# A change to a kernel

A Trainium2 kernel in raw Bass. Each change is traced through the code before it is run; then its result is given, and at the end why.

## The inputs

From the reference program:

~~~python
D_MODEL = 1024
BATCH = 1
SEQ = 256
DEPTH = 2
GRID_W = 64
CTX_LEN = 256
EPS = 1e-6
F32 = jnp.float32
MLA_HEADS = 4
MLA_Q_RANK = 256
MLA_KV_RANK = 128
MLA_NOPE = 64
MLA_ROPE = 32
MLA_V = 64
MLA_QK = MLA_NOPE + MLA_ROPE
Q_BLOCK = 128
ROPE_BASE = 10000.0
HG_HEADS = 4
HG_DK = 64
HG_DV = 64
ML_HEADS = 4
ML_DK = 64
ML_DV = 64
RT_HEADS = 4
RT_DK = 64
RT_DV = 64
CHUNK = 64
N_BRANCH = 4
BRANCH_W = 256
D_FF = 4 * D_MODEL
IN_SIZES = (
    MLA_Q_RANK, MLA_KV_RANK, MLA_ROPE,
    HG_HEADS * HG_DK, HG_HEADS * HG_DV, HG_HEADS * HG_DK, HG_HEADS * HG_DK, HG_HEADS * HG_DV,
    ML_HEADS * ML_DK, ML_HEADS * ML_DK, ML_HEADS * ML_DV, ML_HEADS * ML_DV, 4 * ML_HEADS,
    RT_HEADS * RT_DK, RT_HEADS * RT_DK, RT_HEADS * RT_DV, RT_HEADS * RT_DV,
    N_BRANCH * D_MODEL,
)
IN_WIDTH = sum(IN_SIZES)
kernel_name = 'hybrid_mla_hgrn2_mlstm_retention_dit'
~~~

The reference program's inputs, by name, type and shape:

~~~text
x: float32 [1, 256, 1024]
c: float32 [1, 1024]
ctx: float32 [1, 256, 1024]
c_ctx: float32 [1024]
w_mod: float32 [2, 1024, 6144]
b_mod: float32 [2, 6144]
norm1_g: float32 [2, 1024]
norm2_g: float32 [2, 1024]
w_in: float32 [2, 1024, 7856]
mla_qa_g: float32 [2, 256]
mla_kva_g: float32 [2, 128]
w_uq: float32 [2, 256, 384]
w_ukv: float32 [2, 128, 512]
mla_qn_g: float32 [2, 96]
mla_kn_g: float32 [2, 96]
hg_lb_raw: float32 [2, 256]
hg_norm_g: float32 [2, 64]
ml_gate_b: float32 [2, 16]
ml_norm_g: float32 [2, 64]
rt_decay_logit: float32 [2, 2, 4]
rt_norm_g: float32 [2, 64]
w_branch: float32 [2, 4, 256, 1024]
w_out: float32 [2, 1024, 1024]
w_ff1: float32 [2, 1024, 4096]
w_ff2: float32 [2, 4096, 1024]
~~~

## The kernel

This version passes the check below. Parts that the changes do not touch are left out, as marked.

~~~python
from contextlib import ExitStack
import concourse.bass as bass
from concourse import mybir
ALU = mybir.AluOpType
ACT = mybir.ActivationFunctionType
F32 = mybir.dt.float32
F32R = mybir.dt.float32r
BF16 = mybir.dt.bfloat16
U16 = mybir.dt.uint16
AX_X = mybir.AxisListType.X
P = 128
D = 1024
# ... lines 13 to 25 left out
MERGES = [(l, n, m) for l in range(DEPTH) for n in (2 - 1, 2, 3, 0) for m in range(KD)]
SLOTS = 3
SLOT = KD * 256 + 2 * 256
IN_COLS = {
    "ql": (0, 256), "kv": (256, 384), "kr": (384, 416),
    "hq": (416, 672), "hv": (672, 928), "hff": (928, 1184), "hfb": (1184, 1440), "hg": (1440, 1696),
    "mq": (1696, 1952), "mk": (1952, 2208), "mv": (2208, 2464), "mo": (2464, 2720), "mg": (2720, 2736),
# ... lines 33 to 36 left out
FILL = {
    0: [("hg", 0), ("hg", 1)],
    1: [("mq", 0)], 2: [("mq", 1)], 4: [("mk", 0)], 8: [("mk", 1)],
    16: [("mv", 0), ("mv", 1)], 32: [("mv", 2), ("mv", 3)], 64: [("mo", 0)],
    128: [("mo", 1)],
# ... lines 42 to 49 left out
    def at(self, event):
        return self.sem, self.reached.get(event, 1)
# ... lines 52 to 80 left out
PARTED = [("in", n) for n in ("hff", "hfb", "hv", "hg", "mq", "mk", "mv", "mo", "rq", "rk", "rv", "rg")]
# ... lines 82 to 87 left out
def in_parts(l, n):
    return n != ML or l == 0
def part_key(l, part):
    return (part[0], l) + part[1:]
def part_product(l, part):
    kind, j = part[0], part[-1]
    if kind == "in":
        return j, l, 3 if j in VALUES else 1
    return ("wo", l, 2 * j + 1) if kind == "out" else ("gt", l, part[1], 2 * j + 1)
# ... lines 97 to 106 left out
def ff_product(l, f, j=1):
    kind, _, b, *half = ff_block(l, f)
    return ("f1", l, 2 * b + j) if kind == "ff1" else ("f2", l, b, half[0])
def gate_blocks(l, n, js=range(4)):
    return [key for j in js for key in [("gate", l, n, j)] + extra(l, "gate", (n, j))]
def weight_plan():
    plan = []
    for l in range(DEPTH):
        for n in ("hff", "hfb", "hq", "hv", "hg", "mq", "mk", "mv", "mo", "rq", "rk", "rv", "rg"):
# ... lines 116 to 143 left out
def build(nc, io, reached):
    with ExitStack() as ctx:
# ... lines 146 to 157 left out
        SG = sb("SG", 3 * T)[:, :].rearrange("p (a t) -> p a t", a=3)
# ... lines 159 to 174 left out
        with ExitStack() as shared:
            H, OUT, ACC, arena, X, ring, crow = [shared.enter_context(nc.sbuf_tensor(name, [P, units * T + PADDED.get(name, 0)], F32))
                                  for name, units in (("H", KD), ("OUT", 4), ("ACC", KD), ("arena", 45), ("X", KD),
                                                      ("ring", SLOTS * SLOT // T), ("crow", 4))]
        parts = ctx.enter_context(nc.sbuf_tensor("parts", [P, (3 * KD + 4 + 45 + SLOTS * SLOT // T + 4) * T + sum(PADDED.values())], F32R))
# ... lines 180 to 183 left out
        X = X[:, PADDED["X"]:].rearrange("p (k t) -> p k t", k=KD)
# ... lines 185 to 246 left out
        def branch_before(n, j):
            i = PARTED.index(("gate", n, j)) - 2
            before = PARTED[i]
            return before[1:] if before[0] == "gate" else None
# ... lines 251 to 356 left out
        s_ml = signal("mixer_low")
# ... lines 358 to 368 left out
        new_last = {}
# ... lines 370 to 373 left out
        def sources(key):
            kind, l = key[0], key[1]
            if kind == "mod" and key[1:] in MIXER_DOTS + DOTS:
                n = (MIXER_DOTS + DOTS).index(key[1:])
                return [(0, 2048, io["w_mod_rows"][:, n * 2048:(n + 1) * 2048])]
            if kind == "mod":
                return [(0, 2048, io["w_mod"][:, key[2] * 2048:(key[2] + 1) * 2048])]
            if kind == "in":
                a, b = IN_COLS[key[2]]
                main = [(0, KD * (b - a), io["w_in"][l, :, KD * a:KD * b])]
                if key[2] != "mo":
# ... lines 385 to 388 left out
            if kind == "gate":
# ... lines 390 to 393 left out
            if kind == "up":
                return [(0, 768, io["w_uq"][l]), (768, 1280, io["w_ukv"][l])]
            if kind == "out":
                return [(0, 2048, io["w_out"][l, :, key[2] * 2048:(key[2] + 1) * 2048])]
            if kind == "ff1":
# ... lines 399 to 403 left out
        for n, key in enumerate(plan):
            slot_count[n % SLOTS] += 16 * len(sources(key))
            ready.append(slot_count[n % SLOTS])
        def weights(pe, key, cols=None):
            n = place[key]
            pe.wait_ge(loaded[n % SLOTS].sem, ready[n])
            return ring[:, (n % SLOTS) * SLOT:(n % SLOTS + 1) * SLOT]
        FW, BW = slice(0, 64), slice(64, P)
        def bank_of(name):
            return PS[banks.get(name, 0)]
        def read(eng, name):
            eng.wait_ge(*product.at(name))
            return bank_of(name)
        def freed(name, sig, event):
            new_frees[name] = (sig, event)
        def lgam(l, d, h):
            return sm[:, 8 * l + 4 * d + h:8 * l + 4 * d + h + 1]
        def quad(h):
            return slice(32 * h, 32 * h + 32)
        def first_key(t):
            return t // 2 * 2
        block = ctx.enter_context(nc.Block())
        @block.tensor
        def _(pe):
            turn = [0]
            holder = {}
            def bank(name, fixed=None):
                b = ROTATING + fixed if fixed is not None else turn[0] % ROTATING
                turn[0] += fixed is None
                before = holder.get(b)
                if before is not None and frees:
                    sig, event = frees[before]
                    pe.wait_ge(*signals[sig].at(event))
                holder[b] = name
                new_banks[name] = b
                return PS[b]
            def dense(name, w, cols, rhs, kt, n, m=P):
                ps = bank(name)
                for k in range(kt):
                    last = pe.matmul(ps[0:m, 0:n], w[:, k, cols:cols + m], rhs[:, k, 0:n],
                                     start=(k == 0), stop=(k == kt - 1))
                last.then_inc(*product.up(name))
            def split(l, part):
                kind, c = part[0], 256
                if kind == "in":
                    a, b = IN_COLS[part[1]]
                    c = b - a
                return [w[:, 0:KD * c].rearrange("p (k c) -> p k c", k=KD) for w in (high_of(part), low_of(l, part))]
            def parted(key, l, part, j, x_hi, x_lo, n, first=None, m=P, fixed=None):
                w_hi, w_lo = split(l, part)
                ps = bank(key, fixed)
                c = slice(j * P, j * P + m)
                for k in range(KD):
                    if j == 0 and k % 4 == 0:
                        pe.wait_ge(*s_ml.at(("w", l, part, k // 4)))
                    if first:
                        pe.wait_ge(*s_ml.at((first, l, k)))
                    hi, lo = [in_turns(x[:, k, 0:n]) for x in (x_hi, x_lo)]
                    pe.matmul(ps[0:m, 0:n], w_hi[:, k, c], hi, start=(k == 0), stop=False)
                    pe.matmul(ps[0:m, 0:n], w_hi[:, k, c], lo, start=False, stop=False)
                    last = pe.matmul(ps[0:m, 0:n], w_lo[:, k, c], hi, start=False, stop=(k == KD - 1))
                last.then_inc(*product.up(key))
            def value_step(l, name, j, k, ps):
                w_hi, w_lo = split(l, ("in", name))
                t = slice(j * P, (j + 1) * P)
                if j == 0 and k % 4 == 0:
                    pe.wait_ge(*s_ml.at(("w", l, ("in", name), k // 4)))
                hi, lo = in_turns(w_hi[:, k, :]), in_turns(w_lo[:, k, :])
                pe.matmul(ps[:, 0:256], M_HI[l][:, k, t], hi, start=(k == 0), stop=False)
                pe.matmul(ps[:, 0:256], M_HI[l][:, k, t], lo, start=False, stop=False)
                last = pe.matmul(ps[:, 0:256], M_LO[l][:, k, t], hi, start=False, stop=(k == KD - 1))
                if k == KD - 1:
                    last.then_inc(*product.up((name, l, j)))
            def proj(l, name, j):
                nt = T if l == 0 else LAT
                key = (name, l, j)
                new_last[("in", l, name)] = key
                if name in VALUES:
                    ps = bank(key)
                    for k in range(KD):
                        value_step(l, name, j, k, ps)
                else:
                    parted(key, l, ("in", name), j, M_HI[l], M_LO[l],
                           nt if name in ("hq", "hg", "mq", "mo", "rq", "rg", "ql") else T)
            def gate_products(l):
                new_last[("in", l, "mo")] = ("mgp", l)
                pe.wait_ge(*s_ml.at(("mg", l)))
                ps = bank(("mgp", l))
                for k in range(KD):
                    for x in (M_HI[l], M_LO[l]):
                        last = pe.matmul(ps[0:96, :], MG_W[:, k, :], in_turns(x[:, k, :]), start=(k == 0 and x is M_HI[l]),
                                         stop=(k == KD - 1 and x is M_LO[l]))
                last.then_inc(*product.up(("mgp", l)))
            def gate_columns(l):
                pe.wait_ge(*s_pa.at(("mgc", l)))
                ps = bank(("mg", l, 0))
                for i in range(4):
                    for r in (FW, BW):
                        last = pe.matmul(ps[r, i * 16:(i + 1) * 16], SG[64:96, 0, i * P + r.start:i * P + r.stop],
                                         tab("sel16")[64:96], start=True, stop=True)
                last.then_inc(*product.up(("mg", l, 0)))
            def rope_sum(l):
                ps = bank(("krope", l))
                for h in range(HEADS):
                    last = pe.matmul(ps[quad(h), :], tab("sel", 64), SG[0:64, 0, :], start=True, stop=True)
                last.then_inc(*product.up(("krope", l)))
            def modulate_rows(ps, w, i, first, last_one):
                for k in range(KD):
                    c = 32 * (k % 4)
                    last = pe.matmul(ps[c:c + 32, 0:256], conditions(k, i), w[:, k, :],
                                     start=(first and k < 4), stop=(last_one and k >= 4))
                return last
            def condition_rows():
                for q in range(4):
                    ps = bank(("crow", q), fixed=q - ROTATING)
                    pe.wait_ge(*s_sil.at("row"))
                    pe.matmul(ps[:, :], ones_row, crow_row[:, q * T:(q + 1) * T], start=True, stop=True)\
                        .then_inc(*product.up(("crow", q)))
            def busy(name, n):
                ps = bank(("busy",) + name, fixed=1)
                for i in range(n):
                    last = pe.matmul(ps[:, 0:256], tab("ident"), tf[:, 0:256], start=True, stop=True)
                last.then_inc(*product.up(("busy",) + name))
                new_frees[("busy",) + name] = ("product", ("busy",) + name)
            def warm(n):
                for i in range(n):
                    pe.matmul(PS[ROTATING - 1][:, 0:256], tab("ident"), tf[:, 0:256], start=True, stop=True)
            def first_rows(i):
                if i == 0:
                    pe.wait_ge(*s_sil.at("wide"))
                ps = bank(("mrow", i), fixed=-2 + i % 2)
                for x in range(2):
                    pe.wait_ge(s_first[2 * i + x].sem, 16)
                    last = modulate_rows(ps, first_block(2 * i + x), x, x == 0, x == 1)
                last.then_inc(*product.up(("mrow", i)))
            def first_columns(i):
                pe.wait_ge(*s_row.at(("row", i)))
                ps = bank(("mcol", i), fixed=1)
                for j in range(2):
                    a = 256 * (i % 2) + j * P
                    for r in (FW, BW):
                        last = pe.matmul(ps[r, 4 * j:4 * j + 4], SQ[:, 0, a + r.start:a + r.stop], tab("sel")[:, 0:4],
                                         start=True, stop=True)
                last.then_inc(*product.up(("mcol", i)))
            def first_products(l):
                tiles = [(bank((name, l, j)), name, j) for name, j in FIRST_TILES]
                if l == 0:
                    first_columns(0)
                    warm(4)
                for k in range(KD):
                    pair = k // 2 + 1 if l == 0 and k % 2 == 0 and k // 2 + 1 < FIRST else None
                    pe.wait_ge(*s_h.at(("h", l, 0, k)))
                    for ps, name, j in tiles:
                        w_hi = split(l, ("in", name))[0][:, k, j * P:(j + 1) * P]
                        if k % 4 == 0:
                            pe.wait_ge(*s_mh.at(("w", l, ("in", name), k // 4)))
                        pe.matmul(ps[:, :], w_hi, in_turns(M_HI[l][:, k, :]), start=(k == 0), stop=False)
                    for ps, name, j in tiles:
                        w_lo = split(l, ("in", name))[1][:, k, j * P:(j + 1) * P]
                        if k % 4 == 0:
                            pe.wait_ge(*s_ml.at(("w", l, ("in", name), k // 4)))
                        pe.matmul(ps[:, :], w_lo, in_turns(M_HI[l][:, k, :]), start=False, stop=False)
                    if pair:
                        first_rows(pair)
                    pe.wait_ge(*s_hl.at(("ml", l, k)))
                    for ps, name, j in tiles:
                        w_hi = split(l, ("in", name))[0][:, k, j * P:(j + 1) * P]
                        last = pe.matmul(ps[:, :], w_hi, in_turns(M_LO[l][:, k, :]), start=False, stop=(k == KD - 1))
                        if k == KD - 1:
                            last.then_inc(*product.up((name, l, j)))
                            new_last[("in", l, name)] = (name, l, j)
                    if pair:
                        first_columns(pair)
            def last_output_tiles(l):
                w_hi, w_lo = split(l, ("out", 3))
                for s in range(2):
                    a = slice(s * LAT, (s + 1) * LAT)
                    for m in (KD - 2, KD - 1):
# ... lines 582 to 586 left out
                        for k in range(KD):
                            if s == 0 and m == KD - 2 and k % 4 == 0:
                                pe.wait_ge(*s_ml.at(("w", l, ("out", 3), k // 4)))
# ... lines 590 to 594 left out
                new_last[("out", l, 3)] = ("wo", l, KD - 1)
# ... lines 596 to 651 left out
            def merge(l, n, ms=range(KD), ahead=()):
                nt = T if l == 0 else LAT
                last_round = 1 if l == 0 else 0
                for m in ms:
# ... lines 656 to 660 left out
                    if in_parts(l, n):
# ... lines 662 to 666 left out
                    if i:
                        new_last[("gate", l, n, j)] = ("br", l, n, m)
            def branch_parted(l, n, j, i, nt):
# ... lines 670 to 674 left out
                if i == 0:
                    pe.wait_ge(*s_ml.at(("branch", l, n, j)))
                for k in range(2):
                    if i + j == 0:
                        pe.wait_ge(*s_ml.at(("out", l, n, k)))
# ... lines 680 to 791 left out
            def hgrn_values(l):
                new_last[("in", l, "rv")] = ("rv", l, 3)
# ... lines 794 to 825 left out
            def mlstm_rows(l):
                pe.wait_ge(*s_lv.at(("before", l, 1, 3)))
# ... lines 828 to 936 left out
            def mla_heads(l):
# ... lines 938 to 975 left out
                new_last[("up", l)] = ("av", l, 1)
# ... lines 977 to 1032 left out
            def ff_multiply(l, f):
                nt = T if l == 0 else LAT
                kind, _, b, *half = ff_block(l, f)
                kt, width = (KD, 256) if kind == "ff1" else (16, P)
                w_hi, w_lo = [w.rearrange("p (k c) -> p k c", k=kt) for w in ff_parts(l, f)]
                x_hi, x_lo = (H_HI, H_LO) if kind == "ff1" else (HID_HI, HID_LO)
# ... lines 1039 to 1070 left out
            condition_rows()
            pe.wait_ge(s_tab.sem, 16)
            for l in range(DEPTH):
                nt = T if l == 0 else LAT
                rounds = range(2 if l == 0 else 1)
                norm_sum(l, 0)
                if l == 0:
                    first_rows(0)
                first_products(l)
                def fill(tiles):
                    for name, j in tiles:
                        proj(l, name, j)
                fill([("hq", 0), ("hq", 1)])
                fill([("hv", j) for j in range(4)])
                hgrn_self(l)
                fill(FILL[0])
                for L in LEVELS:
                    hgrn_level(l, L)
                    fill(FILL[L])
                hgrn_cross(l)
                fill(FILL[128])
                hgrn_far(l)
                gate_products(l)
                fill([("rq", 0), ("rq", 1)])
                gate_columns(l)
                fill([("rk", 0), ("rk", 1)])
                mlstm_rows(l)
                hgrn_values(l)
                mlstm_turn(l)
                rope_sum(l)
                for j in range(2):
                    proj(l, "rg", j)
                    if j == 0:
                        for i in range(2):
                            branch_sum(HG, l, i)
                merge(l, HG, [0, 1])
                mlstm(l)
                proj(l, "kv", 0)
                for j in range(2):
                    proj(l, "ql", j)
                for g in rounds:
                    branch_turn(ML, l, g)
                merge(l, ML, [0])
                retention_turn(l)
                mla_heads(l)
                retention(l)
                gate(l, RT, 0)
                for j in range(2):
                    branch_sum(RT, l, j)
                gate(l, RT, 1)
                mla_scores(l, 0)
                merge(l, RT, [0, 1], ahead=[(RT, 0), (RT, 1)])
                for t, (before, after) in enumerate(RT_FILL[l]):
                    merge(l, RT, before)
                    if not before:
                        gate(l, MLA, 0)
                    mla_weights(l, t)
                    merge(l, RT, after)
                    if not after:
                        gate(l, MLA, 1)
                    if t + 1 < nt // P:
                        mla_scores(l, t + 1)
                    else:
                        mla_spread(l)
                    mla_output(l, t)
                gate(l, MLA, AHEAD[l] - 1)
                merge(l, MLA, ahead=[(MLA, m) for m in range(AHEAD[l])])
                for b in range(4 if l else 3):
                    for j in range(2):
                        parted(("wo", l, 2 * b + j), l, ("out", b), j, A_HI[:, :, inner(l)], A_LO[:, :, inner(l)], nt,
                               "a" if b + j == 0 else None)
                    new_last[("out", l, b)] = ("wo", l, 2 * b + 1)
                if l == 0:
                    last_output_tiles(l)
                    ff_first_halves(l)
                else:
                    norm_sum(l, 1)
                    ff_first(l)
                for f in range(1, FF_STEPS):
                    if f > 1:
# ... lines 1151 to 1156 stand in the diff
                    last = blocks_last[plan[n - SLOTS]]
                    before = plan[n - SLOTS]
# ... lines 1159 to 1164 stand in the diff
                    sp.dma_start(ring[:, base + a:base + b], src).then_inc(loaded[n % SLOTS].sem, 16)
            sp.dma_start(csv, io["c"]).then_inc(s_cond.sem, 16)
            sp.dma_start(crow_row, io["c_rows"][0:1]).then_inc(s_crow_mixer.sem, 16)
            for i in range(2):
                sp.dma_start(X[:, 4 * i:4 * i + 4], io["x"][:, 4 * i:4 * i + 4]).then_inc(s_input[i].sem, 16)
            def load_first(i):
                for x in range(2):
                    a = (i + FIRST * x) * 2048
                    sp.dma_start(unit(4 * (2 * i + x), 4), io["w_mod"][:, a:a + 2048]).then_inc(s_first[2 * i + x].sem, 16)
            sp.dma_start(tf[:, :], io["tables"]).then_inc(s_tab.sem, 16)
            sp.dma_start(par[:, :], io["params"]).then_inc(s_par.sem, 16)
            load_first(0)
            for i in range(2):
                _, _, src = sources(plan[i])[0]
                sp.dma_start(ring[:, i * SLOT:i * SLOT + 1024], src[:, 0:1024]).then_inc(s_half[i].sem, 16)
            load_first(1)
            load_first(2)
            for i in range(2):
                _, _, src = sources(plan[i])[0]
                sp.dma_start(ring[:, i * SLOT + 1024:i * SLOT + 2048], src[:, 1024:2048]).then_inc(loaded[i].sem, 16)
            load_first(3)
            load(2)
            sp.dma_start(tb[:, :], io["tables16"]).then_inc(s_masks.sem, 16)
            def load_home(b):
                n = MIXER_DOTS.index((0, b)) * 2048
                sp.dma_start(home(b), io["w_mod_rows"][:, n:n + 2048]).then_inc(s_home[b].sem, 16)
            for b, pair in ((8, 1), (9, 2), (10, 2), (11, 3)):
                sp.wait_ge(*product.at(("mrow", pair)))
                load_home(b)
            for n in range(3, len(plan)):
                load(n)
                if plan[n] == ("in", 0, "mo"):
                    sp.wait_ge(*s_hl.at(("ml", 0, KD - 1)))
                    load_home(15)
                if plan[n][0] == "gate" and plan[n][2:] == (HG, 1):
                    l = plan[n][1]
                    sp.wait_ge(*product.at(("o", HG, l, 1)))
                    sp.wait_ge(*s_hd.at(("early", l, 256)))
                    sp.dma_start(RTAB, io["tables_rt"]).then_inc(s_rtab.sem, 16)
                if plan[n][:3] == ("gate", 0, MLA) and plan[n][3] < 3:
                    b = 17 + plan[n][3]
                    sp.wait_ge(*s_dot.at(("mod", 0, b - 1)))
                    load_home(b)
                if plan[n] == ff_block(0, 2):
                    sp.wait_ge(*product.at(("wo", 0, KD - 1)))
                    sp.dma_start(crow, io["c_rows"]).then_inc(s_crow.sem, 16)
                if plan[n] == ("in", 1, "hq"):
                    for i, ks in enumerate((slice(0, 6), slice(6, KD))):
                        sp.wait_ge(*s_x.at(("x", 0, 1, ks.stop - 1)))
                        sp.dma_start(io["spill"][:, ks], X[:, ks, 0:LAT]).then_inc(s_spill[i].sem, 16)
                if plan[n][0] == "gate" and plan[n][2:] == (RT, 2):
                    l = plan[n][1]
                    sp.wait_ge(*s_og.at(("og", RT, l, 1)))
                    if l:
                        for i in range(2):
                            sp.wait_ge(s_spill[i].sem, 16)
                    sp.dma_start(XR[:, :, 0:LAT] if l else XR, io["spill"] if l else io["x"]).then_inc(s_xr.sem, 16)
                    if l == 0:
                        sp.wait_ge(*product.at(("o", RT, 0, 1)))
                        sp.dma_start(unit(13, 4), io["c_rows"]).then_inc(s_crow_late.sem, 16)
                        load_home(16)
                if plan[n][0] == "up":
                    sp.wait_ge(*s_og.at(("og", HG, plan[n][1], 1)))
                    sp.dma_start(unit(27), io["tables_mla"]).then_inc(s_atab.sem, 16)
            for ks in (slice(0, 4), slice(4, 7), slice(7, KD)):
                sp.wait_ge(*s_x.at(("x", DEPTH - 1, 1, ks.stop - 1)))
                sp.dma_start(io["out"][:, ks], X[:, ks, 0:LAT]).then_inc(s_out.sem, 16)
            sp.wait_ge(s_out.sem, 3 * 16)
        @block.scalar
        def _(act):
            def square(l, w, k):
                n = T if (w == 0 or l == 0) else LAT
                if l == 0 and w == 0 and k % 4 == 0:
                    act.wait_ge(s_input[k // 4].sem, 16)
                if l > 0 or w > 0:
                    x = (l if w else l - 1, 0 if w else 1, k)
                    if k == KD - 1:
                        for s in range(n // LAT):
                            a = slice(s * LAT, (s + 1) * LAT)
                            act.wait_ge(*s_x.at(("x", *x) if (s + 1) * LAT == n else ("first", *x)))
                            act.activation(ACC[:, k, a], X[:, k, a], ACT.Square, scale=D ** -0.5)\
# ... lines 1246 to 1356 left out
            def part_high(l, part):
                before = before_part(l, part) if part in PARTED else None
                if before:
                    act.wait_ge(*product.at(before))
# ... lines 1361 to 1369 left out
                if part[0] == "gate" and in_parts(l, part[1]):
# ... lines 1371 to 1373 left out
                    act.activation(branch_high(n, j), raw[:, 2048:2560].rearrange("p (k c) -> p k c", k=2), ACT.Copy)\
                        .then_inc(*s_mh.up(("branch", l, n, j)))
# ... lines 1376 to 1389 left out
            def gate_high(l):
                raw = weights(act, ("in", l, "mo"))[:, 2048:2048 + KD * 48]
                act.activation(MG_W[:, :, 64:80], raw[:, 0:KD * 16].rearrange("p (k c) -> p k c", k=KD), ACT.Copy)
                act.activation(MG_W[:, :, 0:32], raw[:, KD * 16:KD * 48].rearrange("p (k c) -> p k c", k=KD), ACT.Copy)\
                    .then_inc(*s_mh.up(("mg", l)))
            def gate_rows(l):
                ps = read(act, ("mgp", l))
                freed(("mgp", l), "projected_scalar", ("mgc", l))
# ... lines 1398 to 1428 left out
            def evac(l, name, j):
# ... lines 1430 to 1456 left out
                elif name == "mo":
# ... lines 1458 to 1512 left out
            def gate(l, n, m):
# ... lines 1514 to 1517 left out
                if i >= 3:
                    before = MERGES[i - 3]
                    act.wait_ge(*(s_mv.at(("mp", *before)) if before[1] == HG else s_ma.at(("acc", *before))))
# ... lines 1521 to 1538 left out
            def mlstm_gates(l):
                act.preload_act_table_set("natural_log_exp_and_others")
                act.wait_ge(*s_pv.at(("mg", l, 0)))
# ... lines 1542 to 1594 left out
            def mla_latents(l):
# ... lines 1596 to 1605 left out
                if in_parts(l, ML):
# ... lines 1607 to 1674 left out
            for l in range(DEPTH):
# ... lines 1676 to 1700 left out
                part_high(l, ("in", "mo"))
                gate_high(l)
                hgrn_halves(l)
                evac(l, "mo", 0)
# ... lines 1705 to 1732 left out
                for t, (before, after) in enumerate(RT_FILL[l]):
                    merge(l, RT, before)
                    if not before:
# ... lines 1736 to 1770 left out
        def _(dve):
# ... lines 1772 to 1886 left out
            def part_low(l, part, halves=range(2)):
# ... lines 1888 to 1892 left out
                for x in halves:
                    c = slice(h * x, h * (x + 1))
                    dve.wait_ge(*s_mh.at(("w", l, part, x)))
                    dve.tensor_tensor(lo[:, c], raw[:, c], hi[:, c], ALU.subtract).then_inc(*s_ml.up(("w", l, part, x)))
                if part[0] == "gate" and in_parts(l, part[1]):
                    n, j = part[1:]
                    dve.wait_ge(*s_mh.at(("branch", l, n, j)))
                    dve.tensor_tensor(branch_low(l, n, j), raw[:, 2048:2560].rearrange("p (k c) -> p k c", k=2),
                                      branch_high(n, j), ALU.subtract).then_inc(*s_ml.up(("branch", l, n, j)))
            def out_low(n, l):
                nt = T if l == 0 else LAT
                for j in range(2):
                    dve.wait_ge(*s_mh.at(("out", l, n, j)))
                    dve.tensor_tensor(OUT_LO[n][:, j, 0:nt], OUT[:, n % 2, j, 0:nt], OUT_HI[n][:, j, 0:nt], ALU.subtract)\
                        .then_inc(*s_ml.up(("out", l, n, j)))
            def gate_low(l):
                a = (place[("in", l, "mo")] % SLOTS) * SLOT + 2048
                gate, rope = [ring[:, x:y].rearrange("p (k c) -> p k c", k=KD) for x, y in
                              ((a, a + KD * 16), (a + KD * 16, a + KD * 48))]
                dve.wait_ge(*s_mh.at(("mg", l)))
                dve.tensor_tensor(MG_W[:, :, 80:96], gate, MG_W[:, :, 64:80], ALU.subtract)
                dve.tensor_tensor(MG_W[:, :, 32:64], rope, MG_W[:, :, 0:32], ALU.subtract).then_inc(*s_ml.up(("mg", l)))
            def merged_low(l, ks):
                nt = T if l == 0 else LAT
                for k in ks:
                    dve.wait_ge(*s_mh.at(("a", l, k)))
                    dve.scalar_tensor_tensor(out=by_halves(A_LO[:, k, inner(l)]), in0=from_turns(ACC[:, k, 0:nt]), scalar=0.5,
                                             in1=by_halves(A_HI[:, k, inner(l)]),
                                             op0=ALU.mult, op1=ALU.subtract)\
                        .then_inc(*s_ml.up(("a", l, k)))
            def split_low(l, f, xs=range(2)):
# ... lines 1924 to 1930 left out
                new_last[ff_block(l, f)] = ff_product(l, f) if f == 2 else (l, f, 1)
# ... lines 1932 to 1951 left out
            def mixer_dot(b):
# ... lines 1953 to 1975 left out
                new_last["mod", 0, b] = ("mod", 0, b)
                if (0, b) in SUMS:
                    dot_sums(*SUMS[0, b])
            def dot(key):
# ... lines 1980 to 1996 left out
                new_last[key] = key
# ... lines 1998 to 2014 left out
            def evac(l, name, j):
# ... lines 2016 to 2030 left out
                elif name == "mg":
# ... lines 2032 to 2099 left out
                dve.tensor_tensor(F_AT[2 * L], f[:, :, :, 0], f[:, :, :, 1], ALU.mult).then_inc(*s_hd.up(("gate", l, 2 * L)))
# ... lines 2101 to 2133 left out
            def branch_tokens(l):
# ... lines 2135 to 2150 left out
                for g in rounds:
                    a = slice(g * LAT, (g + 1) * LAT)
                    dve.wait_ge(*s_pa.at(("mo", l, 1)))
# ... lines 2154 to 2159 left out
                if in_parts(l, ML):
                    out_low(ML, l)
            def merge(l, n, ms=range(KD), parts=True):
                nt = T if l == 0 else LAT
                for m in ms:
# ... lines 2165 to 2169 left out
                    g, branch = SG[:, MERGES.index((l, n, m)) % 3, 0:nt], ps[:, 0:nt]
                    if not in_parts(l, n):
                        g, branch = from_turns(g), by_halves(branch)
                    dve.scalar_tensor_tensor(out=ACC[:, m, 0:nt] if n == HG else g, in0=g, scalar=1.0, in1=branch,
# ... lines 2174 to 2177 left out
            def mlstm_gates(l):
                g = gates.rearrange("p s (d x h) -> p s d x h", d=2, x=2)
                dve.wait_ge(*s_pv.at(("mg", l, 0)))
# ... lines 2181 to 2189 left out
                for d, seq in ((0, (2, 3, 0, 1)), (1, (3, 2, 1, 0))):
                    dve.wait_ge(*s_lv.at(("logf", l)))
                    last = dve.tensor_copy(lbefore[:, seq[1], d, :], logf[:, seq[0], d, :])
                    for i in (1, 2):
                        last.then_inc(*s_lv.up(("before", l, d, i)))
                        dve.wait_ge(*s_lv.at(("before", l, d, i)))
                        last = dve.tensor_tensor(lbefore[:, seq[i + 1], d, :], lbefore[:, seq[i], d, :],
                                                 logf[:, seq[i], d, :], ALU.add)
                    last.then_inc(*s_lv.up(("before", l, d, 3)))
# ... lines 2199 to 2392 left out
            def residual(l, product_key, event):
# ... lines 2394 to 2398 left out
                for s in range(nt // LAT):
# ... lines 2400 to 2402 left out
                    out, before = X[:, m, a], x[:, m, a]
# ... lines 2404 to 2406 left out
                    else:
                        out, before = by_halves(out), by_halves(before)
                    last = dve.scalar_tensor_tensor(out=out, in0=value, scalar=modv[:, l, 16 + 24 * w + m, s:s + 1],
                                                    in1=before, op0=ALU.mult, op1=ALU.add)
# ... lines 2411 to 2419 left out
            for l in range(DEPTH):
# ... lines 2421 to 2446 left out
                for L in LEVELS:
# ... lines 2448 to 2455 left out
                    for name in {1: ("mk",), 4: ("mv",), 16: ("mo",)}.get(L, ()):
# ... lines 2457 to 2465 left out
                for name, j in (("rq", 0), ("rq", 1), ("mg", 0)):
# ... lines 2467 to 2498 left out
                for t, (before, after) in enumerate(RT_FILL[l]):
                    merge(l, RT, before)
                    if not before:
# ... lines 2502 to 2542 left out
                for f in range(FF_STEPS):
                    kind, _, b, *half = ff_block(l, f)
                    if kind == "ff1":
# ... lines 2546 to 2550 left out
                    if kind == "ff1":
# ... lines 2552 to 2564 left out
        def _(pool):
            def merge(l, n, ms=range(KD)):
                nt = T if l == 0 else LAT
                for m in ms:
                    pool.wait_ge(*s_mv.at(("mp", l, n, m)))
                    before = MERGES[MERGES.index((l, n, m)) - KD]
                    if before[1] != HG:
                        pool.wait_ge(*s_ma.at(("acc", *before)))
# ... lines 2573 to 2622 left out
        new["block_last"], new["frees"], new["banks"] = new_last, new_frees, new_banks
# ... lines 2624 to 2672 left out
def kernel(x, c, ctx, c_ctx, w_mod, b_mod, norm1_g, norm2_g, w_in, mla_qa_g, mla_kva_g, w_uq, w_ukv,
# ... lines 2674 to 2743 left out
    def program(reached):
        nc = bacc.Bacc("TRN2", target_bir_lowering=False, num_devices=1, dynamic_dma_scratch_size=1024)
        io = {n: nc.dram_tensor(f"in_{n}", a.shape, mb.dt.from_np(a.dtype), kind="ExternalInput").ap()
              for n, a in arrays.items()}
        io["out"] = nc.dram_tensor("out_0", (P, KD, LAT), mb.dt.float32, kind="ExternalOutput").ap()
        io["spill"] = nc.dram_tensor("spilled_rows", (P, KD, LAT), mb.dt.float32, kind="Internal").ap()
# ... lines 2750 to 2757 left out
~~~

## The check

Each version is built for the chip and then run in the instruction-level simulator with its race detector on. The run must end, and the outputs must be finite and agree with the reference within bounds. A version can fail by a data race, a semaphore race, a deadlock, NaN or inf, wrong values, a read of memory that it has not written, or a refusal by the build. The simulator fills memory that was never written with NaN and refuses most reads of bytes that still belong to an earlier tile.

## Change 1, to the kernel above

~~~diff
--- before.py
+++ after.py
@@ -1151,6 +1151,13 @@
                         ff_multiply(l, f)
         @block.sync
         def _(sp):
+            def split_done(key):
+                kind, l = key[0], key[1]
+                if kind == "in":
+                    return ("mg", l) if key[2] == "mo" else ("w", l, ("in", key[2]), 1)
+                if kind == "out":
+                    return "w", l, ("out", key[2]), 1
+                return ("branch", l, key[2], key[3]) if kind == "gate" and in_parts(l, key[2]) else None
             def load(n):
                 key = plan[n]
                 if n >= SLOTS and blocks_last:
@@ -1159,6 +1166,8 @@
                     user = s_wlo if before[0] in ("ff1", "ff2") and last[0] in range(DEPTH) else product
                     if before[0] == "mod" and before[1:] in MIXER_DOTS + DOTS:
                         user = s_dot
+                    if split_done(before):
+                        user, last = s_ml, split_done(before)
                     sp.wait_ge(*user.at(last))
                 base = (n % SLOTS) * SLOT
                 for a, b, src in sources(key):
~~~

### Trace

1. Inventory of the diff.
 - Hunk 1 adds `split_done(key)` on sync. It maps `in` keys to `("w", l, ("in", name), 1)`, or `("mg", l)` for `mo`; `out` keys to `("w", l, ("out", b), 1)`; and parted `gate` keys to `("branch", l, n, j)`. Everything else gives None.
 - Hunk 2, in `load`, replaces the pair (`product`, `blocks_last[...]`) by (`s_ml`, that event). It governs when DMA may overwrite `ring` slot `n % 3` (2560 fp32 columns each).

2. Do the new events exist? `part_low` does `.then_inc(*s_ml.up(("w", l, part, x)))` for x = 0, 1. `gate_low` raises `("mg", l)`. The gate branch raises `("branch", l, n, j)`. The key forms agree with the PE waits `s_ml.at(("w", l, part, k // 4))` and `s_ml.at(("branch", l, n, j))`. A `mod` key gives None and keeps `s_dot`; `ff1`/`ff2` keep `s_wlo` or `product`; `up` keeps `product`. The names close.

3. Can the earlier release deadlock? The split waits on the loaded block and on a previous part's product (`act.wait_ge(*product.at(before))`). The old wait on a block's last product already needed that block's split, because PE waits on `s_ml` before multiplying. The new wait is met no later than the old one, so no new cycle forms.

4. Semaphore order: `loaded[n % 3]` now rises earlier, but the raw readers wait with `wait_ge` on cumulative counts, and the split they feed precedes the next DMA into that slot. The printed `s_ml` increments all come from DVE. No fault is visible there.

5. Are the raw readers finished? Scalar makes the high half and raises `s_mh`; DVE waits for it, then computes `raw - hi`. For `mo`, `gate_high` comes after `part_high`, and `gate_low` waits for `("mg", l)` on `s_mh`. For a gate, the branch subtraction follows both "w" halves on DVE. The original fp32 block is therefore consumed once the event is reached, provided DVE's `("mg", l)` follows its `mo` halves, whose calls are left out.

6. Does PE still read anything in the slot afterwards? `split` returns `high_of(part), low_of(l, part)`. The high location needs no layer. The low one needs `l`, just as `branch_high(n, j)` stands against `branch_low(l, n, j)`. A layer is what `place[key]` needs to give a slot. The F32R tensor `parts` has size `(3 * KD + 4 + 45 + SLOTS * SLOT // T + 4) * T` plus padding, so it spans the ring as well as the other shared tensors. That extent allows an F32R low part in the slot. The bodies of `low_of` and `branch_low` are left out, so this is strong inference, not a printed address.

7. Test against feed-forward. The old code used `s_wlo` for `ff1`/`ff2` when `last[0] in range(DEPTH)`, and `new_last[ff_block(l, f)] = ff_product(l, f) if f == 2 else (l, f, 1)`. Release after splitting is thus used for most ff blocks, while f = 2 waits for its multiply. This fits a scheme in which some split operands remain in the ring until PE finishes. The in, out and gate blocks all had PE-last releases.

8. Follow one block. The printed plan order is hff 0, hfb 1, hq 2, hv 3, hg 4, mq 5, mk 6; lines after it are omitted, but hv fits slot 0. Its next tenant, n = 6 if nothing is inserted, formerly waited for `product` event `("hv", 0, 3)`. `value_step` reads `w_lo[:, k, :]` for k = 0..7 at each j = 0..3, 32 reads in all. PE waits for the second half only at j = 0, k = 4. The new DMA may start as soon as that half exists, so tiles j = 1..3 and the tail of j = 0 have low reads outstanding. With `low_of` in slot 0, the DMA writes columns PE reads.

9. Middle and last cases. A gate block's branch columns 2048:2560 are released at `("branch", l, n, j)`, the very event on which PE begins `branch_parted`. An `out` block is released before its `wo` products; for `("out", 3)` at l = 0 these run through `("wo", 0, KD - 1)`. The same exposure repeats. For the `mg` columns alone the release is sound, since PE reads `MG_W`, but the `mo` low half shares the exposure.

10. Does anything else order DMA after PE? `load` has only this wait. The Trainium skill's DMA page gives the completion semaphore as the ordering an author has, and its overview says engines synchronize only through semaphores. Sync's occasional other waits, such as `("ml", 0, KD - 1)`, do not cover each block's last product.

11. Weighing: names, counts and progress close. The riskiest access is the refill DMA against PE's low-part reads. It would be an unordered write and read for the detector before any value comparison. Only an unseen separate home for every low part would save it. A data race is forecast.

Verdict before the run: it fails with a data race (chance of passing: 17 in 100).

### Result

The version failed with a data race.

~~~text
RaceCondition: Single-core race (core 0)
READ(parts) without proper synchronization with prior op WRITE(ring) that updates loaded0 to 32, but this READ only waited on loaded0 >= 16. The prior op is SDMA packets on HWDGE queue of SP (qSPDynamicHW) engines 0,1,2,3,4,5,6,7,8,9,10,11,12,13,14,15 (#24 on engine 0).
Prior Instruction I-10475 :  SP DMACopy wait:S[mixer_low]>=3 out=[dt.float32@ring_set:[[7680, 128], [1, 2048]]] in=[dt.float32@in_w_in_set+5376:[[62848, 128], [1, 2048]]] queue=qSPDynamicHW mode=Copy oob_is_err=True cce_op=AluOpType.bypass single_packet=False ant_dge_precooked=True  update:S[loaded0]+=16
Current Instruction I-261 :  PE Matmult out=[dt.float32@ps0_set:[[512, 128], [1, 512]]] in=[dt.float32r@parts_set+2688:[[47360, 128], [1, 256], [256, 2]], dt.float32r@parts_set+38912:[[47360, 128], [1, 128]]] start_tensor_calc=False stop_tensor_calc=False tile_size=(128, 128) tile_position=(0, 0) 
~~~

## Why change 1 failed

Another version passed the same check. Against the failing version:

~~~diff
--- before.py
+++ after.py
@@ -486,7 +486,6 @@
                     parted(key, l, ("in", name), j, M_HI[l], M_LO[l],
                            nt if name in ("hq", "hg", "mq", "mo", "rq", "rg", "ql") else T)
             def gate_products(l):
-                new_last[("in", l, "mo")] = ("mgp", l)
                 pe.wait_ge(*s_ml.at(("mg", l)))
                 ps = bank(("mgp", l))
                 for k in range(KD):
@@ -1151,13 +1150,6 @@
                         ff_multiply(l, f)
         @block.sync
         def _(sp):
-            def split_done(key):
-                kind, l = key[0], key[1]
-                if kind == "in":
-                    return ("mg", l) if key[2] == "mo" else ("w", l, ("in", key[2]), 1)
-                if kind == "out":
-                    return "w", l, ("out", key[2]), 1
-                return ("branch", l, key[2], key[3]) if kind == "gate" and in_parts(l, key[2]) else None
             def load(n):
                 key = plan[n]
                 if n >= SLOTS and blocks_last:
@@ -1166,9 +1158,9 @@
                     user = s_wlo if before[0] in ("ff1", "ff2") and last[0] in range(DEPTH) else product
                     if before[0] == "mod" and before[1:] in MIXER_DOTS + DOTS:
                         user = s_dot
-                    if split_done(before):
-                        user, last = s_ml, split_done(before)
                     sp.wait_ge(*user.at(last))
+                    if before[0] == "in" and before[2] == "mo":
+                        sp.wait_ge(*s_ml.at(("mg", before[1])))
                 base = (n % SLOTS) * SLOT
                 for a, b, src in sources(key):
                     sp.dma_start(ring[:, base + a:base + b], src).then_inc(loaded[n % SLOTS].sem, 16)
~~~

The new wait frees a ring slot when the split is finished, but the low half stays in that slot and TensorE still multiplies it.

The DMA fills slot 0 from column 0. Its source offset 5376 is 8 × 672, so it is block `hv`, the second load (`loaded0` to 32). The shared row has 47360 columns. Taking off `crow` (2048) and `ring` (7680) puts the ring at 37632, assuming the left-out padding lies before it. Operand 38912 is therefore slot 0, column 1280. In a 256-wide block that is k = 5, tile 0 of the low half. Output width 512 and the unset start and stop flags fit `pe.matmul(ps[:, :], w_lo, ...)` in `first_products`, for `hff`.

SP waited for `mixer_low` >= 3, which fits the second-half split of `hff`. That same event lets TensorE begin k = 4 to 7, so k = 5 is unordered with the refill.

Deleting `split_done` and its override restores the `product` wait, raised by a block's last multiply. This is a cure. The added `("mg", ...)` wait also holds the `mo` slot until DVE has read its raw gate columns.

The deciding rule, that engines are ordered only by semaphores, is the Trainium skill's overview. A chip is exposed too: new weights can replace low halves before they are read. Actual corruption was not run.

The trace in hindsight. Steps 6 and 8 decided it: PE still reads the low half in the slot, and the refill no longer waits for PE. Step 6 rested on the left-out `low_of`, and step 7 was an analogy. The printed operand at 38912, inside the ring's range, settles that doubt. Step 8 followed the release of `hv`, with 8 × 4 = 32 low reads, while the message catches the release before it: `hff` giving slot 0 to `hv`. The mechanism is the same. Step 9's gate and `out` cases, partly on left-out bodies, are not settled by the message. The passing version has none of these early releases. The proviso in step 5 on the order of DVE's calls for `mo` is also left open.

To carry over. When a slot's release moves from last use to the end of a conversion, find where each converted half is stored. If one is written back in place, the refill must still wait for the last engine that reads that half.
